# A change to a kernel

A Trainium2 kernel in Tile. Each change is traced through the code before it is run; then its result is given, and at the end why.

## The inputs

From the reference program:

~~~python
D_MODEL = 1024
BATCH = 1
SEQ = 2048
DEPTH = 1
DEC_BATCH = 8
DEC_SEQ = 8
PAST_LEN = 16384
PAGE_SIZE = 128
MIX_WIDTH = D_MODEL
RET_HEADS = 4
RET_DK = (MIX_WIDTH // 2) // RET_HEADS
RET_DV = RET_DK
RET_W = RET_HEADS * RET_DK
HG_HEADS = 4
HG_DK = (MIX_WIDTH - RET_W) // HG_HEADS
HG_DV = HG_DK
HG_W = HG_HEADS * HG_DK
IN_COLS = 4 * RET_W + 4 * HG_W
D_FF = 4 * D_MODEL
CHUNK = 64
ROPE_BASE = 10000.0
NORM_EPS = 1e-6
kernel_name = "retnet_hgrn2_parallel_heads_step"
_drawn_inputs = setup_inputs
def setup_inputs(seed: int = 0) -> dict:
    key = jax.random.key(seed)
    ks = jax.random.split(key, 16)
    f32 = jnp.float32
    nrm = lambda k, shape, s: jax.random.normal(k, shape, f32) * s
    return {
        "x_prompt": nrm(ks[0], (BATCH, SEQ, D_MODEL), 1.0),
        "x_sample": nrm(ks[1], (DEC_BATCH, DEC_SEQ, D_MODEL), 1.0),
        "state_ret": nrm(ks[2], (DEPTH, DEC_BATCH, RET_HEADS, RET_DK, RET_DV), 0.3),
        "state_hgrn": nrm(ks[3], (DEPTH, DEC_BATCH, HG_HEADS, HG_DK, HG_DV), 0.3),
        "norm_mix_w": 1.0 + nrm(ks[4], (DEPTH, D_MODEL), 0.02),
        "w_in": nrm(ks[5], (DEPTH, D_MODEL, IN_COLS), D_MODEL ** -0.5),
        "ret_norm_w": 1.0 + nrm(ks[6], (DEPTH, RET_DV), 0.02),
        "hgrn_norm_w": 1.0 + nrm(ks[7], (DEPTH, HG_DV), 0.02),
        "lb_logits": nrm(ks[8], (DEPTH + 1, HG_W), 0.5),
        "w_out": nrm(ks[9], (DEPTH, MIX_WIDTH, D_MODEL), MIX_WIDTH ** -0.5),
        "norm_ffn_w": 1.0 + nrm(ks[10], (DEPTH, D_MODEL), 0.02),
        "w_up": nrm(ks[11], (DEPTH, D_MODEL, D_FF), D_MODEL ** -0.5),
        "w_down": nrm(ks[12], (DEPTH, D_FF, D_MODEL), D_FF ** -0.5),
        "final_norm_w": 1.0 + nrm(ks[13], (D_MODEL,), 0.02),
    }
def setup_inputs(seed=0):
    import zlib
    import numpy as np
    out = dict(_drawn_inputs(seed))
    spreads = {}
    factors = {'ret_norm_w': 6.779, 'hgrn_norm_w': 6.822, 'norm_ffn_w': 3.486, 'final_norm_w': 2.737}
    for name, (base, spread) in spreads.items():
        noise = np.random.default_rng([zlib.crc32(name.encode()), seed]).standard_normal(out[name].shape)
        drawn = base * np.exp(spread * noise) if base else spread * noise
        out[name] = __import__('jax').numpy.asarray(drawn.astype(out[name].dtype))
    for name, factor in factors.items():
        out[name] = (out[name] * factor).astype(out[name].dtype)
    return out
~~~

## The kernel

This version passes the check below. Parts that the changes do not touch are left out, as marked.

~~~python
from collections import deque
from contextlib import ExitStack
import numpy as np
import concourse.bass as bass
from concourse import mybir
F32 = mybir.dt.float32
F32R = mybir.dt.float32r
U8 = mybir.dt.uint8
AF = mybir.ActivationFunctionType
ALU = mybir.AluOpType
P = 128
D = 1024
KB = D // P
# ... lines 14 to 16 left out
NS = NSEQ * SLEN
PAST = 16384
H = 4
DK = 128
FF = 4096
# ... lines 22 to 28 stand in the diff
GROUPS = ((NS, 0, 640), (0, 640, 640), (0, 1280, 768))
NT = NS + SEQ
WT = 1024
N_IN, N_OUT, N_UP, N_DN = 32, 8, 32, 32
W_OUT0 = N_IN
W_UP0 = W_OUT0 + N_OUT
W_DN0 = W_UP0 + N_UP
NW = W_DN0 + N_DN
C_ID = 0
C_RM = C_ID + P
C_RS = C_RM + H * P
C_GQ = C_RS + H * P
C_GS = C_GQ + H * P
C_KS = C_GS + H * NS
C_KSS = C_KS + H
C_SM = C_KSS + H
NCONST = C_SM + NSEQ
V_MIX, V_FFN, V_FIN, V_RN, V_HN, V_LB = 0, 8, 16, 24, 25, 26
NVEC = V_LB + 2 * H
def constants():
# ... lines 49 to 53 left out
    same = (s // SLEN == t // SLEN) & (s < NS) & (t < NS)
    for h, g in enumerate(GAM):
        dec = np.where(s <= t, g ** np.maximum(t - s, 0), 0.0) * sc
        c[:, C_RM + h * P:C_RM + (h + 1) * P] = dec
        c[:, C_RS + h * P:C_RS + (h + 1) * P] = np.where(same, dec, 0.0)
        c[:, C_GQ + h * P:C_GQ + (h + 1) * P] = g ** (t + 1.0)
        c[:, C_GS + h * NS:C_GS + (h + 1) * NS] = g ** (np.arange(NS) % SLEN + 1.0)
        c[:, C_KS + h] = sc * g ** (P - 1.0 - s[:, 0])
        c[:, C_KSS + h] = np.where(s[:, 0] < NS, sc * g ** (SLEN - 1.0 - s[:, 0] % SLEN), 0.0)
    c[:, C_SM:C_SM + NSEQ] = (s // SLEN == np.arange(NSEQ)[None, :])
    m = np.zeros((P, 2 * NLV, P), np.float32)
    for i, w in enumerate(LEVELS + (1,)):
        lv = (s // (2 * w) == t // (2 * w)) & (s % (2 * w) < w) & (t % (2 * w) >= w)
        m[:, i] = lv
        m[:, NLV + i] = lv & (s < NS) & (t < NS) & (w < SLEN)
    m[:, NLV - 1] = s == t
    m[:, 2 * NLV - 1] = (s == t) & (s < NS)
# ... lines 71 to 74 left out
    cs = np.zeros((P, 2, NT), np.float32)
# ... lines 76 to 85 left out
def lay_out_weights(w_in, w_out, w_up, w_down):
    w = np.empty((NW, P, WT), np.float32)
    wi = w_in.reshape(KB, P, 8, H, DK)
    i = 0
    for part, p in in_blocks():
        if part != "v":
            w[i] = wi[:, :, part, p].transpose(1, 0, 2).reshape(P, WT)
# ... lines 93 to 98 left out
    wo = w_out.reshape(2, H, P, KB, P)
    for ps in (range(0, H - 1), range(H - 1, H)):
        bl = [wo[kind, p, :, n] for n in range(KB) for p in ps for kind in (1, 0)]
# ... lines 102 to 104 left out
    wu = w_up.reshape(KB, P, FF // P, P)
# ... lines 106 to 114 left out
class Kernel:
    def __init__(self, tc, I, O):
        self.tc, self.nc, self.I, self.O = tc, tc.nc, I, O
        self.sides = deque()
    def tick(self):
        while self.sides:
            try:
                next(self.sides[0])
                return
            except StopIteration:
                self.sides.popleft()
    def flush(self):
        while self.sides:
            for _ in self.sides.popleft():
# ... lines 129 to 143 stand in the diff
            self.wts[j] = (hi, lo)
            self.w_next += 1
        return self.wts[i]
    def next_weight(self):
        i = self.w_use
        self.w_use += 1
        r = self.weight(i)
        self.wts.pop(i - 4, None)
        return r
    def take(self, n):
        out = []
        for _ in range(n):
            if not self.blocks:
                hi, lo = self.next_weight()
# ... lines 158 to 179 stand in the diff
    def rsqrt(self, out, src, scratch, eps):
        self.nc.scalar.activation(scratch, src, AF.Ln, bias=eps)
        self.nc.scalar.activation(out, scratch, AF.Exp, scale=-0.5)
    def sigmoid(self, out, src):
        self.nc.scalar.activation(out, src, AF.Sigmoid)
        with self.tc.high_priority():
            self.tc.keep_in_program_order(self.nc.scalar.preload_act_table_set("natural_log_exp_and_others"))
    def mm(self, cols=512):
        return self.pm.tile([P, 512], F32, tag="mm", name="mm")[:, :cols]
    def build(self):
        nc, tc, I = self.nc, self.tc, self.I
        with ExitStack() as ctx:
# ... lines 192 to 197 stand in the diff
            self.w_next = self.w_use = 0
# ... lines 199 to 210 stand in the diff
            self.ones_d = cp.tile([P, P], F32, name="ones_d")
            self.ones_h = cp.tile([P, P], F32, name="ones_h")
            nc.vector.memset(self.ones_d, 1.0 / D)
            nc.vector.memset(self.ones_h, 1.0 / DK)
            eps = cp.tile([P, 2], F32, name="eps")
            nc.vector.memset(eps[:, 0:1], EPS)
            nc.vector.memset(eps[:, 1:2], EPS * DK)
            self.eps, self.eps_h = eps[:, 0:1], eps[:, 1:2]
            self.con, self.vec, self.msk = con, vec, msk
            self.ident = con[:, C_ID:C_ID + P]
            gs = []
            off = 0
            for ns, p0, n in GROUPS:
                g = type("G", (), {})()
                g.ns, g.p0, g.n, g.T, g.off = ns, p0, n, ns + n, off
                off += g.T
                nch = n // C
                first = nch // 2
# ... lines 229 to 239 stand in the diff
            nc.gpsimd.memset(self.reset, 1.0)
            nc.gpsimd.memset(self.reset[:, P:].rearrange("p (c t) -> p c t", t=SLEN)[:, :, 0:1], 0.0)
            self.S = cp.tile([P, 2 * H, P], F32, name="S")
            self.AT = [cp.tile([P, 3, P], F32, name=f"AT{i}") for i in range(2)]
            for a in self.AT:
# ... lines 245 to 248 left out
            for i, g in enumerate(gs):
                if i:
                    self.sides.append(self.finish(gs[i - 1]))
                self.mix(g)
                self.out_proj(g)
# ... lines 254 to 261 stand in the diff
        t = cp.tile([P, 6, H], F32, name="lbt")
        self.lb = cp.tile([P, H], F32, name="lb")
        self.a1 = cp.tile([P, H], F32, name="a1")
        self.na1 = cp.tile([P, H], F32, name="na1")
        mx, e0, e1, sm = t[:, 0], t[:, 1], t[:, 2], t[:, 3]
        nc.vector.tensor_tensor(out=mx, in0=l0, in1=l1, op=ALU.max)
        nc.vector.tensor_tensor(out=t[:, 4], in0=l0, in1=mx, op=ALU.subtract)
        nc.vector.tensor_tensor(out=t[:, 5], in0=l1, in1=mx, op=ALU.subtract)
        nc.scalar.activation(t[:, 1:3], t[:, 4:6], AF.Exp)
        nc.vector.tensor_tensor(out=sm, in0=e0, in1=e1, op=ALU.add)
        nc.vector.reciprocal(sm, sm)
        nc.vector.tensor_tensor(out=self.lb, in0=e0, in1=sm, op=ALU.mult)
# ... lines 274 to 280 stand in the diff
    def mean_sq(self, g, sq_sum):
        T2 = g.T // 2
        out = []
        for hf in range(2):
            ps = self.mm(T2)
            self.nc.tensor.matmul(ps, self.ones_d, sq_sum[:, hf * T2:(hf + 1) * T2], start=True, stop=True)
            out.append(ps)
        return out
    def add_square(self, g, acc, src):
        nc, T = self.nc, g.T
        t = self.get()
        nc.scalar.activation(t[:, :T], src[:, :T], AF.Square)
        if acc is None:
            return t
        nc.gpsimd.tensor_tensor(out=acc[:, :T], in0=acc[:, :T], in1=t[:, :T], op=ALU.add)
        return acc
# ... lines 297 to 334 stand in the diff
            if prev is not None:
                self.gates(g, prev)
            self.project(g, p, b)
            self.flush()
            self.sides.append(self.mixer(g, p, b))
            prev = b
# ... lines 341 to 368 stand in the diff
            xs, q = self.get(), self.get()
            nc.scalar.copy(self.v2(xs, g)[0:64], pj[64:128])
            nc.scalar.copy(self.v2(xs, g)[64:128], pj[0:64])
            nc.vector.tensor_tensor(out=self.v2(q, g), in0=pj, in1=self.v2(g.cos, g), op=ALU.mult)
            nc.gpsimd.tensor_tensor(out=xs[:, :T], in0=xs[:, :T], in1=g.sin[:, :T], op=ALU.mult)
            nc.vector.tensor_tensor(out=q[:, :T], in0=q[:, :T], in1=xs[:, :T], op=ALU.add)
# ... lines 375 to 383 stand in the diff
                for kb in range(KB):
                    hh, hl = g.h[kb]
                    cols = slice((kb % 4) * 256, (kb % 4 + 1) * 256)
                    wh, wl = w[kb // 4][0][:, cols], w[kb // 4][1][:, cols]
# ... lines 388 to 405 stand in the diff
        return out
    def sample_queries(self, g, q):
        for i in range(2):
            z = g.qm[i][:, 32 * i:32 * i + 4 * 136].rearrange("p (s r) -> p s r", r=136)[:, :, 0:SLEN]
            self.nc.gpsimd.tensor_copy(z, q[:, 32 * i:32 * i + 32].rearrange("p (s r) -> p s r", r=SLEN))
    def sample_out(self, g, po, v, AT, s0):
        nc = self.nc
        nc.tensor.matmul(po[:, 0:P], v, AT, start=True, stop=False)
        for i in range(2):
            for s in range(4):
                nc.tensor.matmul(po[:, 0:P], s0[i][:, s * P:(s + 1) * P], g.qm[i][:, s * P:(s + 1) * P],
                                 start=False, stop=i == 1 and s == 3)
    def sample_update(self, v, kt, s0, which, h, decay):
        nc = self.nc
        dst = self.O["ret_s"] if which == 0 else self.O["hg_s"]
        for i in range(2):
            vm = self.get()
            v3 = vm[:, :512].rearrange("p (s v) -> p s v", v=P)
            m = self.con[:, C_SM + 4 * i:C_SM + 4 * i + 4]
            nc.vector.tensor_tensor(out=v3, in0=v.unsqueeze(1).to_broadcast([P, 4, P]),
                                    in1=m.unsqueeze(2).to_broadcast([P, 4, P]), op=ALU.mult)
            ps = self.mm()
            nc.tensor.matmul(ps, kt, vm[:, :512], start=True, stop=True)
            st = s0[i][:, :512]
            st3 = st.rearrange("p (s v) -> p s v", v=P)
            if which == 0:
                nc.vector.scalar_tensor_tensor(out=st, in0=st, scalar=decay, in1=ps, op0=ALU.mult, op1=ALU.add)
            else:
                nc.gpsimd.tensor_tensor(out=st3, in0=st3, in1=decay[:, 4 * i:4 * i + 4].unsqueeze(2).to_broadcast([P, 4, P]), op=ALU.mult)
                nc.vector.tensor_tensor(out=st, in0=st, in1=ps, op=ALU.add)
            nc.sync.dma_start(dst[4 * i:4 * i + 4, h].rearrange("s d v -> d s v"), st3)
    def transposes(self, src, cols, scale=None):
        nc = self.nc
        out = self.get()
        for i in range(0, len(cols), 3):
            part = cols[i:i + 3]
            ps = self.mm(len(part) * P)
            for j, c in enumerate(part):
                nc.tensor.transpose(ps[:, j * P:(j + 1) * P], src[:, c], self.ident)
            dst = out[:, i * P:(i + len(part)) * P]
            if scale is None:
# ... lines 447 to 452 stand in the diff
        return (0 if g.ns and seg[0] == 0 else a), g.ns + C * (seg[-1] + 1)
    def mixer(self, g, p, b):
        nc, T, n0 = self.nc, g.T, g.ns
        con, msk = self.con, self.msk
        n = g.n // C
        q, k, f = b["q"], b["k"], b["f"]
        rq, rk = b["rq"], b["rk"]
        cols = [slice(n0 + C * c, n0 + C * (c + 1)) for c in range(n)]
        lf, bb = self.get(), self.get()
        nc.scalar.activation(lf[:, :T], f[:, :T], AF.Ln)
        for c in cols:
            nc.vector.tensor_tensor_scan(out=bb[:, c], data0=self.reset[:, :C], data1=lf[:, c], initial=0.0,
                                         op0=ALU.mult, op1=ALU.add)
        if n0:
            nc.vector.tensor_tensor_scan(out=bb[:, :NS], data0=self.reset[:, P:], data1=lf[:, :NS], initial=0.0,
                                         op0=ALU.mult, op1=ALU.add)
        def blocks(x, w, a):
            return x[:, a:T].rearrange("p (n h m) -> p n h m", h=2, m=w)
        def level(w):
            a = 0 if w < SLEN else n0
            dd, qk = self.get(), self.get()
            nb = (T - a) // (2 * w)
            B4, D4, Q4 = blocks(bb, w, a), blocks(dd, w, a), blocks(qk, w, a)
            mid = B4[:, :, 0, w - 1:w].to_broadcast([P, nb, w])
            nc.gpsimd.tensor_tensor(out=D4[:, :, 0, :], in0=mid, in1=B4[:, :, 0, :], op=ALU.subtract)
            nc.gpsimd.tensor_tensor(out=D4[:, :, 1, :], in0=B4[:, :, 1, :], in1=mid, op=ALU.subtract)
            nc.scalar.activation(dd[:, a:T], dd[:, a:T], AF.Exp)
# ... lines 480 to 486 stand in the diff
                for j, c in enumerate(seg):
# ... lines 488 to 531 stand in the diff
            nc.gpsimd.tensor_tensor(out=kd[:, a:e].rearrange("p (n m) -> p n m", m=w),
                                    in0=b3[:, :, w - 1:w].to_broadcast([P, (e - a) // w, w]), in1=b3, op=ALU.subtract)
# ... lines 534 to 550 stand in the diff
        )
        o = [self.get(), self.get()]
        g.o[p] = o
        todo = []
        for i, seg in enumerate(g.segs):
            a, e = self.seg_cols(g, seg)
            po = [self.po.tile([P, 512], F32, tag="po", name="po") for _ in range(2)]
            if a == 0 and n0:
# ... lines 559 to 565 stand in the diff
                yield
                self.sample_out(g, po[1], b["vs"][1], self.ATs, s0)
                last = eb[:, :NS].rearrange("p (s j) -> p s j", j=SLEN)[:, :, SLEN - 1]
                self.sample_update(b["vs"][1], kts_h, s0, 1, p, last)
# ... lines 570 to 581 stand in the diff
                    psS = ps[:, hd * P:(hd + 1) * P]
                    if first:
                        nc.vector.tensor_copy(S, psS)
                    else:
                        dec = eb[:, cols[c].stop - 1:cols[c].stop] if hd else GAM[p] ** C
                        nc.vector.scalar_tensor_tensor(out=S, in0=S, scalar=dec, in1=psS, op0=ALU.mult, op1=ALU.add)
                for t in todo:
                    t()
                todo = []
                yield
# ... lines 592 to 599 stand in the diff
        sq, og = self.get(), self.get()
        nc.scalar.activation(sq[:, :n], po[:, :n], AF.Square)
        nc.vector.tensor_tensor(out=og[:, :n], in0=po[:, :n], in1=gate[:, a:e], op=ALU.mult)
        def rest():
            ps = self.mm(n)
            nc.tensor.matmul(ps, self.ones_h, sq[:, :n], start=True, stop=True)
# ... lines 606 to 621 stand in the diff
            pj = self.proj(g, self.take(2 * (H - 1)), acts)
            acc = self.get()
# ... lines 624 to 631 stand in the diff
            nc.vector.tensor_tensor(out=self.v2(acc, g), in0=pj, in1=self.v2(acc, g), op=ALU.add)
            wf = self.vec[:, V_FFN + n:V_FFN + n + 1]
# ... lines 634 to 650 stand in the diff
    def up(self, g):
        nc, T = self.nc, g.T
        u = []
        for _ in range(4):
            pj = self.proj(g, self.take(KB), g.h2)
            r, hi, lo = self.get(), self.getr(), self.getr()
            nc.scalar.activation(self.v2(r, g), pj, AF.Relu)
            nc.scalar.activation(hi[:, :T], r[:, :T], AF.Square)
            nc.vector.tensor_tensor(out=r[:, :T], in0=r[:, :T], in1=r[:, :T], op=ALU.mult)
# ... lines 660 to 674 stand in the diff
        for f in range(8):
            if f == 6 and nxt is not None:
                self.sides.append(self.norm_in(nxt))
# ... lines 678 to 707 stand in the diff
    from concourse.bass_utils import run_bass_kernel_spmd as _run
    a = {k: np.asarray(v) for k, v in inputs.items()}
    x = np.concatenate([a["x_sample"].reshape(NS, D), a["x_prompt"].reshape(SEQ, D)], 0)
    parts, off = [], 0
    for ns, p0, n in GROUPS:
        T = ns + n
        parts.append(x[off:off + T].T.reshape(KB, P, T).transpose(1, 0, 2).reshape(P, KB * T))
        off += T
    con, msk, cs = constants()
    col = lambda v: v.reshape(-1, P).T
    lbl = a["lb_logits"].reshape(2 * H, DK).T
    vec = np.concatenate([col(a["norm_mix_w"]), col(a["norm_ffn_w"]), col(a["final_norm_w"]),
                          col(a["ret_norm_w"]), col(a["hgrn_norm_w"]), lbl], 1)
    arrays = {
# ... lines 722 to 725 left out
        "vec": vec,
        "con": con,
        "msk": msk,
        "cs": cs,
    }
    arrays = {k: np.ascontiguousarray(v) for k, v in arrays.items()}
    outs = {
        "y": (P, KB * NT),
        "ret_p": (H, DK, DK),
        "hg_p": (H, DK, DK),
        "ret_so": (NSEQ, H, DK, DK),
        "hg_so": (NSEQ, H, DK, DK),
    }
    nc = _bacc.Bacc("TRN2", target_bir_lowering=False, num_devices=1)
    I = {k: nc.dram_tensor(k, v.shape, mybir.dt.from_np(v.dtype), kind="ExternalInput").ap() for k, v in arrays.items()}
    O = {k: nc.dram_tensor(k, s, F32, kind="ExternalOutput").ap() for k, s in outs.items()}
    O["ret_s"], O["hg_s"] = O["ret_so"], O["hg_so"]
    with _tile.TileContext(nc) as tc:
        Kernel(tc, I, O).build()
    r = _run(nc, [arrays], core_ids=[0]).results[0]
    y = r["y"]
    rows, off = [], 0
    for ns, p0, n in GROUPS:
        T = ns + n
        rows.append(y[:, KB * off:KB * (off + T)].reshape(P, KB, T).transpose(2, 1, 0).reshape(T, D))
# ... lines 751 to 760 left out
~~~

## The check

Each version is built for the chip and then run in the instruction-level simulator with its race detector on. The run must end, and the outputs must be finite and agree with the reference within bounds. A version can fail by a data race, a semaphore race, a deadlock, NaN or inf, wrong values, a read of memory that it has not written, or a refusal by the build. The simulator fills memory that was never written with NaN and refuses most reads of bytes that still belong to an earlier tile. Tile gives a tile its slot at its first write; tiles of one tag take their slots in the order in which the code first writes them, while other ready work may be reordered; a deadlock over slots is found when the kernel is built.

## Change 1, to the kernel above

~~~diff
--- before.py
+++ after.py
@@ -22,7 +22,8 @@
 EPS = 1e-6
 C = 128
 SLAB = 768
-NSLAB = 52
+NSLAB = 46
+NLD = 6
 LEVELS = (64, 32, 16, 8, 4, 2)
 NLV = len(LEVELS) + 2
 GAM = [1.0 - 2.0 ** (-5.0 - h) for h in range(H)]
@@ -129,15 +130,17 @@
                 pass
     def get(self, dt=F32):
         return self.sl.tile([P, SLAB], dt, tag="slab", name="slab")
+    def load(self):
+        return self.ld.tile([P, SLAB], F32, tag="ld", name="ld")
     def getr(self):
         return self.get(F32R)
     def weight(self, i):
-        while self.w_next < min(i + 1 + self.ahead, len(GROUPS) * NW):
+        while self.w_next < min(i + 1 + self.ahead, len(self.stream)):
             j = self.w_next
             raw = self.wp.tile([P, WT], F32, tag="raw", name="raw", bufs=2)
             hi = self.wp.tile([P, WT], F32R, tag="hi", name="hi")
             lo = self.wp.tile([P, WT], F32R, tag="lo", name="lo")
-            self.nc.sync.dma_start(raw, self.I["w"][self.order[j % NW]])
+            self.nc.sync.dma_start(raw, self.I["w"][self.stream[j]])
             self.nc.scalar.copy(hi, raw)
             eng = self.nc.gpsimd if j % 4 else self.nc.vector
             eng.tensor_tensor(out=lo, in0=raw, in1=hi.bitcast(F32), op=ALU.subtract)
@@ -158,22 +161,20 @@
                 self.blocks.extend((hi[:, k * P:(k + 1) * P], lo[:, k * P:(k + 1) * P]) for k in range(WT // P))
             out.append(self.blocks.popleft())
         return out
-    def proj(self, g, blocks, acts):
+    def proj(self, g, blocks, acts, halves=(0, 1)):
         T2 = g.T // 2
         pj = self.pj.tile([P, 2, 512], F32, tag="pj", name="pj")
         n = len(blocks)
         for j, ((wh, wl), (ah, al)) in enumerate(zip(blocks, acts)):
             for q, (w, a) in enumerate(((wh, ah), (wh, al), (wl, ah))):
-                for hf in range(2):
+                for hf in halves:
                     self.nc.tensor.matmul(
                         pj[:, hf, :T2], w, a[:, hf * T2:(hf + 1) * T2],
                         start=j == 0 and q == 0, stop=j == n - 1 and q == 2)
-            if j < n - 1 and j % 3 == 2:
-                self.tick()
-        self.tick()
+            self.tick()
         return pj[:, :, :T2]
     def cut(self, src, hi, lo, T):
-        self.nc.scalar.copy(hi[:, :T], src[:, :T])
+        self.tc.keep_in_program_order(self.nc.scalar.copy(hi[:, :T], src[:, :T]))
         self.nc.vector.tensor_tensor(out=lo[:, :T], in0=src[:, :T], in1=hi.bitcast(F32)[:, :T], op=ALU.subtract)
     def v2(self, slab, g):
         return slab[:, :g.T].rearrange("p (h t) -> p h t", h=2)
@@ -192,6 +193,8 @@
             cp = ctx.enter_context(tc.tile_pool(name="cp", bufs=1))
             self.wp = ctx.enter_context(tc.tile_pool(name="wp", bufs=3))
             self.sl = ctx.enter_context(tc.tile_pool(name="sl", bufs=NSLAB))
+            self.ld = ctx.enter_context(tc.tile_pool(name="ld", bufs=NLD))
+            self.small = ctx.enter_context(tc.tile_pool(name="small", bufs=2))
             self.pj = ctx.enter_context(tc.tile_pool(name="pj", bufs=2, space=bass.MemoryType.PSUM))
             self.pm = ctx.enter_context(tc.tile_pool(name="pm", bufs=2, space=bass.MemoryType.PSUM))
             self.po = ctx.enter_context(tc.tile_pool(name="po", bufs=2, space=bass.MemoryType.PSUM))
@@ -199,12 +202,13 @@
             self.ahead = 2
             self.wts = {}
             self.blocks = deque()
-            self.order = list(range(W_UP0))
+            order = list(range(W_UP0))
             up = [[W_UP0 + 4 * f + i for i in range(4)] for f in range(8)]
             dn = [[W_DN0 + 4 * f + i for i in range(4)] for f in range(8)]
-            self.order += up[0]
+            order += up[0]
             for f in range(8):
-                self.order += (up[f + 1] if f < 7 else []) + dn[f]
+                order += (up[f + 1] if f < 7 else []) + dn[f]
+            self.stream = order * len(GROUPS) + dn[7]
             con = cp.tile([P, NCONST], F32, name="con")
             vec = cp.tile([P, NVEC], F32, name="vec")
             msk = cp.tile([P, 2 * NLV, P], U8, name="msk")
@@ -229,11 +233,14 @@
                 g.segs = [list(range(first)), list(range(first, nch))]
                 gs.append(g)
             nc.scalar.dma_start(vec, I["vec"])
-            for _ in self.norm_in(gs[0]):
-                pass
+            first = self.norm_in(gs[0])
+            self.weight(0)
+            for _ in range(KB):
+                next(first)
+            self.sides.append(first)
             nc.scalar.dma_start(con, I["con"])
             for i in range(0, 2 * NLV, 4):
-                t = self.get()
+                t = self.load()
                 nc.scalar.dma_start(t[:, :4 * P], I["msk"][:, i * P:(i + 4) * P])
                 nc.gpsimd.tensor_copy(msk[:, i:i + 4], t[:, :4 * P].rearrange("p (m t) -> p m t", t=P))
             self.reset = cp.tile([P, P + NS], F32, name="reset")
@@ -254,8 +261,6 @@
                 self.ffn(g, gs[i + 1] if i + 1 < len(gs) else None)
             nc.sync.dma_start(self.O["ret_p"].rearrange("h d v -> d h v"), self.S[:, :H])
             nc.sync.dma_start(self.O["hg_p"].rearrange("h d v -> d h v"), self.S[:, H:])
-            for _ in self.finish(gs[-1]):
-                pass
     def lower_bounds(self, cp):
         nc = self.nc
         l0, l1 = self.vec[:, V_LB:V_LB + H], self.vec[:, V_LB + H:V_LB + 2 * H]
@@ -274,7 +279,7 @@
         nc.vector.tensor_scalar(out=self.a1, in0=self.lb, scalar1=-1.0, scalar2=1.0, op0=ALU.mult, op1=ALU.add)
         nc.vector.tensor_scalar(out=self.na1, in0=self.a1, scalar1=-1.0, scalar2=None, op0=ALU.mult)
     def x_block(self, g, kb):
-        s = self.get()
+        s = self.load()
         o = KB * g.off + kb * g.T
         self.nc.sync.dma_start(s[:, :g.T], self.I["x"][:, o:o + g.T])
         return s
@@ -297,38 +302,46 @@
     def norm_in(self, g):
         nc, T, T2 = self.nc, g.T, g.T // 2
         acc = None
+        g.h = []
         for kb in range(KB):
-            x = self.x_block(g, kb)
+            x, hi, lo = self.x_block(g, kb), self.getr(), self.getr()
+            w = self.vec[:, V_MIX + kb:V_MIX + kb + 1]
+            nc.scalar.activation(hi[:, :T], x[:, :T], AF.Copy, scale=w)
+            nc.vector.scalar_tensor_tensor(out=lo[:, :T], in0=x[:, :T], scalar=w, in1=hi.bitcast(F32)[:, :T],
+                                           op0=ALU.mult, op1=ALU.subtract)
             acc = self.add_square(g, acc, x)
-            yield
-        for _ in range(3):
+            g.h.append((hi, lo))
+            yield
+        cs = self.I["cs"].rearrange("p (a t) -> p a t", a=2)
+        g.cos, g.sin = self.load(), self.load()
+        nc.sync.dma_start(g.cos[:, :T], cs[:, 0, g.off:g.off + T])
+        nc.sync.dma_start(g.sin[:, :T], cs[:, 1, g.off:g.off + T])
+        for _ in range(4):
             yield
         rs, ln = self.get(), self.get()
         for hf, ps in enumerate(self.mean_sq(g, acc)):
             sl = slice(hf * T2, (hf + 1) * T2)
             self.rsqrt(rs[:, sl], ps, ln[:, sl], self.eps)
-        g.h = []
-        for kb in range(KB):
-            x = self.x_block(g, kb)
-            t, hi, lo = self.get(), self.getr(), self.getr()
-            nc.vector.scalar_tensor_tensor(
-                out=t[:, :T], in0=x[:, :T], scalar=self.vec[:, V_MIX + kb:V_MIX + kb + 1], in1=rs[:, :T],
-                op0=ALU.mult, op1=ALU.mult)
-            self.cut(t, hi, lo, T)
-            g.h.append((hi, lo))
-            if kb % 2:
-                yield
+        g.rs = rs
+        yield
+        g.starts = ([0] if g.ns else []) + [g.ns + C * c for c in range(g.n // C)]
+        g.rt = self.small.tile([P, 2, 8], F32, tag="rt", name="rt")
+        for i in range(0, len(g.starts), 3):
+            part = g.starts[i:i + 3]
+            ps = self.mm(len(part) * P)
+            for j, c in enumerate(part):
+                nc.tensor.matmul(ps[:, j * P:(j + 1) * P], acc[:, c:c + C], self.ones_d, start=True, stop=True)
+            m = len(part)
+            self.rsqrt(g.rt[:, 0, i:i + m], ps.rearrange("p (c t) -> p c t", t=P)[:, :, 0], g.rt[:, 1, i:i + m], self.eps)
+        for t in (g.cos, g.sin):
+            nc.gpsimd.tensor_tensor(out=t[:, :T], in0=t[:, :T], in1=rs[:, :T], op=ALU.mult)
     def mix(self, g):
-        nc, T = self.nc, g.T
-        cs = self.I["cs"].rearrange("p (a t) -> p a t", a=2)
-        g.cos, g.sin = self.get(), self.get()
-        nc.sync.dma_start(g.cos[:, :T], cs[:, 0, g.off:g.off + T])
-        nc.sync.dma_start(g.sin[:, :T], cs[:, 1, g.off:g.off + T])
+        nc = self.nc
         if g.ns:
             g.qm = [self.get(), self.get()]
             for q in g.qm:
                 nc.gpsimd.memset(q, 0.0)
-        g.o = {}
+        g.o, g.oc = {}, {}
         prev = None
         for p in range(H):
             b = {}
@@ -341,28 +354,35 @@
         self.gates(g, prev)
     def block(self, g):
         return self.proj(g, self.take(KB), g.h)
+    def normed(self, g, pj):
+        z = self.get()
+        self.nc.vector.tensor_tensor(out=self.v2(z, g), in0=pj, in1=self.v2(g.rs, g), op=ALU.mult)
+        return z[:, :g.T]
     def gates(self, g, b):
         for key, col in (("gh", V_HN), ("gr", V_RN)):
-            pj = self.block(g)
+            z = self.normed(g, self.block(g))
             sg, q = self.get(), self.get()
-            self.sigmoid(self.v2(sg, g), pj)
-            self.nc.vector.scalar_tensor_tensor(out=self.v2(q, g), in0=pj, scalar=self.vec[:, col:col + 1], in1=self.v2(sg, g),
+            self.sigmoid(sg[:, :g.T], z)
+            self.nc.vector.scalar_tensor_tensor(out=q[:, :g.T], in0=z, scalar=self.vec[:, col:col + 1], in1=sg[:, :g.T],
                                                 op0=ALU.mult, op1=ALU.mult)
             b[key] = q
     def project(self, g, p, b):
         nc, T = self.nc, g.T
         pj = self.block(g)
-        sg, f, k = self.get(), self.get(), self.get()
-        self.sigmoid(self.v2(sg, g), pj)
-        nc.vector.tensor_scalar(out=f[:, :T], in0=sg[:, :T], scalar1=self.a1[:, p:p + 1], scalar2=self.lb[:, p:p + 1],
+        if p == 0 and g.p0 == 0:
+            self.flush()
+        sg = self.normed(g, pj)
+        f, k = self.get(), self.get()
+        self.sigmoid(sg, sg)
+        nc.vector.tensor_scalar(out=f[:, :T], in0=sg, scalar1=self.a1[:, p:p + 1], scalar2=self.lb[:, p:p + 1],
                                 op0=ALU.mult, op1=ALU.add)
-        nc.gpsimd.tensor_scalar(out=k[:, :T], in0=sg[:, :T], scalar1=self.na1[:, p:p + 1], scalar2=self.a1[:, p:p + 1],
+        nc.gpsimd.tensor_scalar(out=k[:, :T], in0=sg, scalar1=self.na1[:, p:p + 1], scalar2=self.a1[:, p:p + 1],
                                 op0=ALU.mult, op1=ALU.add)
         b["f"], b["k"] = f, k
-        pj = self.block(g)
+        z = self.normed(g, self.block(g))
         sg, q = self.get(), self.get()
-        self.sigmoid(self.v2(sg, g), pj)
-        nc.vector.tensor_tensor(out=self.v2(q, g), in0=pj, in1=self.v2(sg, g), op=ALU.mult)
+        self.sigmoid(sg[:, :T], z)
+        nc.gpsimd.tensor_tensor(out=q[:, :T], in0=z, in1=sg[:, :T], op=ALU.mult)
         b["q"] = q
         for key in ("rq", "rk"):
             pj = self.block(g)
@@ -375,9 +395,8 @@
             b[key] = q
         w = [self.next_weight(), self.next_weight()]
         b["vs"], b["vc"] = None, []
-        starts = ([0] if g.ns else []) + [g.ns + C * c for c in range(g.n // C)]
-        for i0 in range(0, len(starts), 3):
-            part = starts[i0:i0 + 3]
+        for i0 in range(0, len(g.starts), SLAB // 256):
+            part = g.starts[i0:i0 + SLAB // 256]
             pj = self.pj.tile([P, 2, 512], F32, tag="pj", name="pjv").rearrange("p a b -> p (a b)")
             v = self.get()
             for i, s in enumerate(part):
@@ -388,18 +407,21 @@
                     for q, (a, ww) in enumerate(((hh, wh), (hh, wl), (hl, wh))):
                         nc.tensor.matmul(pj[:, i * 256:(i + 1) * 256], a[:, s:s + C], ww,
                                          start=kb == 0 and q == 0, stop=kb == KB - 1 and q == 2)
-                self.tick()
+                    if kb % 4 == 3:
+                        self.tick()
                 pair = (v[:, i * 256:i * 256 + P], v[:, i * 256 + P:(i + 1) * 256])
                 if g.ns and s == 0:
                     b["vs"] = pair
                 else:
                     b["vc"].append(pair)
-            nc.scalar.copy(v[:, :256 * len(part)], pj[:, :256 * len(part)])
+            for i in range(len(part)):
+                cc = slice(i * 256, (i + 1) * 256)
+                nc.scalar.activation(v[:, cc], pj[:, cc], AF.Copy, scale=g.rt[:, 0, i0 + i:i0 + i + 1])
     def sample_states(self, which, h):
         out = []
         src = self.I["ret_s"] if which == 0 else self.I["hg_s"]
         for i in range(2):
-            s = self.get()
+            s = self.load()
             self.nc.sync.dma_start(s[:, :512].rearrange("p (s v) -> p s v", v=P),
                                    src[4 * i:4 * i + 4, h].rearrange("s d v -> d s v"))
             out.append(s)
@@ -447,6 +469,7 @@
                 nc.scalar.copy(dst, ps)
             else:
                 nc.scalar.activation(dst, ps, AF.Copy, scale=scale)
+            yield
         return [out[:, i * P:(i + 1) * P] for i in range(len(cols))]
     def seg_cols(self, g, seg):
         a = g.ns + C * seg[0]
@@ -480,7 +503,7 @@
             nc.vector.tensor_tensor(out=Q4[:, :, 0, :], in0=D4[:, :, 0, :], in1=blocks(k, w, a)[:, :, 0, :], op=ALU.mult)
             nc.vector.tensor_tensor(out=Q4[:, :, 1, :], in0=D4[:, :, 1, :], in1=blocks(q, w, a)[:, :, 1, :], op=ALU.mult)
             return qk
-        def scores(i, lhs, rhs):
+        def kept(i, lhs, rhs):
             for seg, at in zip(g.segs, self.AT):
                 m = len(seg)
                 ps = self.mm(m * P)
@@ -488,44 +511,68 @@
                     nc.tensor.matmul(ps[:, j * P:(j + 1) * P], lhs[:, cols[c]], rhs[:, cols[c]], start=True, stop=True)
                 nc.vector.copy_predicated(at[:, :m], msk[:, i].unsqueeze(1).to_broadcast([P, m, P]),
                                           ps.rearrange("p (c t) -> p c t", t=P))
+                yield
             if n0 and (i >= len(LEVELS) or LEVELS[i] < SLEN):
                 ps = self.mm(P)
                 nc.tensor.matmul(ps, lhs[:, :P], rhs[:, :P], start=True, stop=True)
                 nc.vector.copy_predicated(self.ATs, msk[:, NLV + i], ps)
+                yield
+        def corners(w, qk):
+            nb = P // (2 * w)
+            for seg, at in zip(g.segs, self.AT):
+                m = len(seg)
+                ps = self.mm(m * nb * w)
+                for j, c in enumerate(seg):
+                    for r in range(nb):
+                        s0 = cols[c].start + 2 * w * r
+                        nc.tensor.matmul(ps[0:w, (r * m + j) * w:(r * m + j + 1) * w], qk[:, s0:s0 + w], qk[:, s0 + w:s0 + 2 * w],
+                                         start=True, stop=True)
+                for r in range(nb):
+                    nc.scalar.copy(at[2 * w * r:2 * w * r + w, :m, 2 * w * r + w:2 * w * (r + 1)],
+                                   ps[0:w, r * m * w:(r + 1) * m * w].rearrange("p (c t) -> p c t", t=w))
+                yield
+        def ret_scores():
+            for seg in g.segs:
+                m, c0 = len(seg), seg[0] * P
+                ps = self.mm(m * P)
+                for j, c in enumerate(seg):
+                    nc.tensor.matmul(ps[:, j * P:(j + 1) * P], rk[:, cols[c]], rq[:, cols[c]], start=True, stop=True)
+                nc.vector.tensor_tensor(out=atr[:, c0:c0 + m * P].rearrange("p (c t) -> p c t", t=P), in0=ps.rearrange("p (c t) -> p c t", t=P),
+                                        in1=con[:, C_RM + p * P:C_RM + (p + 1) * P].unsqueeze(1).to_broadcast([P, m, P]), op=ALU.mult)
+                yield
+            if n0:
+                ps = self.mm(P)
+                nc.tensor.matmul(ps, rk[:, :P], rq[:, :P], start=True, stop=True)
+                nc.vector.tensor_tensor(out=ats, in0=ps, in1=con[:, C_RS + p * P:C_RS + (p + 1) * P], op=ALU.mult)
+                yield
         qk = {0: level(LEVELS[0])}
         yield
-        scores(NLV - 1, k, q)
+        atr = self.get()
+        ats = self.get()[:, :P] if n0 else None
+        yield from ret_scores()
         qk[1] = level(LEVELS[1])
+        yield
+        yield from kept(NLV - 1, k, q)
         nc.gpsimd.tensor_tensor(out=f[:, :T], in0=f[:, :T], in1=q[:, :T], op=ALU.mult)
-        yield
-        scores(0, qk[0], qk[0])
         qk[2] = level(LEVELS[2])
         yield
-        atr = self.get()
-        for seg in g.segs:
-            m, c0 = len(seg), seg[0] * P
-            ps = self.mm(m * P)
-            for j, c in enumerate(seg):
-                nc.tensor.matmul(ps[:, j * P:(j + 1) * P], rk[:, cols[c]], rq[:, cols[c]], start=True, stop=True)
-            nc.vector.tensor_tensor(out=atr[:, c0:c0 + m * P].rearrange("p (c t) -> p c t", t=P), in0=ps.rearrange("p (c t) -> p c t", t=P),
-                                    in1=con[:, C_RM + p * P:C_RM + (p + 1) * P].unsqueeze(1).to_broadcast([P, m, P]), op=ALU.mult)
-        if n0:
-            ps = self.mm(P)
-            nc.tensor.matmul(ps, rk[:, :P], rq[:, :P], start=True, stop=True)
-            nc.vector.tensor_tensor(out=atr[:, n * P:(n + 1) * P], in0=ps, in1=con[:, C_RS + p * P:C_RS + (p + 1) * P], op=ALU.mult)
-        for i in range(3, len(LEVELS)):
-            qk[i] = level(LEVELS[i])
-            yield
-            scores(i - 2, qk[i - 2], qk[i - 2])
-        ktr = self.transposes(rk, cols, con[:, C_KS + p:C_KS + p + 1])
-        if n0:
-            kts_r = self.transposes(rk, [slice(0, P)], con[:, C_KSS + p:C_KSS + p + 1])[0]
+        yield from corners(LEVELS[0], qk[0])
+        qk[3] = level(LEVELS[3])
+        yield
+        yield from corners(LEVELS[1], qk[1])
+        qk[4] = level(LEVELS[4])
         nc.gpsimd.tensor_tensor(out=rq[:, n0:T].rearrange("p (c t) -> p c t", t=C), in0=rq[:, n0:T].rearrange("p (c t) -> p c t", t=C),
                                 in1=con[:, C_GQ + p * P:C_GQ + (p + 1) * P].unsqueeze(1).to_broadcast([P, n, C]), op=ALU.mult)
         if n0:
             nc.gpsimd.tensor_tensor(out=rq[:, :NS], in0=rq[:, :NS], in1=con[:, C_GS + p * NS:C_GS + (p + 1) * NS], op=ALU.mult)
         yield
-        scores(len(LEVELS) - 2, qk[len(LEVELS) - 2], qk[len(LEVELS) - 2])
+        ktr = yield from self.transposes(rk, cols, con[:, C_KS + p:C_KS + p + 1])
+        if n0:
+            kts_r = (yield from self.transposes(rk, [slice(0, P)], con[:, C_KSS + p:C_KSS + p + 1]))[0]
+        yield from kept(2, qk[2], qk[2])
+        qk[5] = level(LEVELS[5])
+        yield
+        yield from kept(3, qk[3], qk[3])
         eb, kd = self.get(), self.get()
         for a, e, w in ((n0, T, C),) + (((0, n0, SLEN),) if n0 else ()):
             b3 = bb[:, a:e].rearrange("p (n m) -> p n m", m=w)
@@ -534,17 +581,14 @@
         nc.scalar.activation(kd[:, :T], kd[:, :T], AF.Exp)
         nc.vector.tensor_tensor(out=kd[:, :T], in0=kd[:, :T], in1=k[:, :T], op=ALU.mult)
         nc.scalar.activation(eb[:, :T], bb[:, :T], AF.Exp)
-        yield
-        i = len(LEVELS) - 1
-        scores(i, qk[i], qk[i])
         nc.gpsimd.tensor_tensor(out=q[:, :T], in0=q[:, :T], in1=eb[:, :T], op=ALU.mult)
         yield
-        scores(NLV - 2, k, f)
-        yield
-        kth = self.transposes(kd, cols)
+        yield from kept(NLV - 2, k, f)
+        yield from kept(4, qk[4], qk[4])
+        kth = yield from self.transposes(kd, cols)
         if n0:
-            kts_h = self.transposes(kd, [slice(0, P)])[0]
-        yield
+            kts_h = (yield from self.transposes(kd, [slice(0, P)]))[0]
+        yield from kept(5, qk[5], qk[5])
         heads = (
             (0, self.S[:, p], rq, ktr, lambda i, c: atr[:, c * P:(c + 1) * P]),
             (1, self.S[:, H + p], q, kth, lambda i, c: self.AT[i][:, c - g.segs[i][0]]),
@@ -559,7 +603,7 @@
                 s0 = self.sample_states(0, p)
                 self.sample_queries(g, rq)
                 yield
-                self.sample_out(g, po[0], b["vs"][0], atr[:, n * P:(n + 1) * P], s0)
+                self.sample_out(g, po[0], b["vs"][0], ats, s0)
                 self.sample_update(b["vs"][0], kts_r, s0, 0, p, GAM[p] ** SLEN)
                 s0 = self.sample_states(1, p)
                 self.sample_queries(g, q)
@@ -570,12 +614,13 @@
                 yield
             for c in seg:
                 first = g.p0 == 0 and c == 0
-                ps = self.mm(2 * P)
                 for hd, S, qd, kt, at in heads:
                     dst = po[hd][:, cols[c].start - a:cols[c].stop - a]
                     nc.tensor.matmul(dst, b["vc"][c][hd], at(i, c), start=True, stop=first)
                     if not first:
                         nc.tensor.matmul(dst, S, qd[:, cols[c]], start=False, stop=True)
+                yield
+                ps = self.mm(2 * P)
                 for hd, S, qd, kt, at in heads:
                     nc.tensor.matmul(ps[:, hd * P:(hd + 1) * P], kt[c], b["vc"][c][hd], start=True, stop=True)
                 for hd, S, qd, kt, at in heads:
@@ -592,8 +637,12 @@
             for hd in range(2):
                 todo.append(self.gate_norm(g, po[hd], a, e, b["gh" if hd else "gr"], self.eps_h if hd else self.eps, o[hd]))
         yield
+        yield
         for t in todo:
             t()
+            yield
+        if p == H - 1:
+            self.cut_heads(g, p)
     def gate_norm(self, g, po, a, e, gate, eps, o):
         nc = self.nc
         n = e - a
@@ -606,16 +655,17 @@
             self.rsqrt(sq[:, :n], ps, sq[:, :n], eps)
             nc.vector.tensor_tensor(out=o[:, a:e], in0=og[:, :n], in1=sq[:, :n], op=ALU.mult)
         return rest
+    def cut_heads(self, g, p):
+        g.oc[p] = []
+        for hd in (1, 0):
+            hi, lo = self.getr(), self.getr()
+            self.cut(g.o[p][hd], hi, lo, g.T)
+            g.oc[p].append((hi, lo))
     def out_proj(self, g):
         nc, T = self.nc, g.T
-        def cut_heads(p):
-            out = []
-            for hd in (1, 0):
-                hi, lo = self.getr(), self.getr()
-                self.cut(g.o[p][hd], hi, lo, T)
-                out.append((hi, lo))
-            return out
-        acts = [a for p in range(H - 1) for a in cut_heads(p)]
+        for p in range(H - 1):
+            self.cut_heads(g, p)
+        acts = [a for p in range(H - 1) for a in g.oc[p]]
         g.acc, g.h2 = [], []
         for n in range(KB):
             x = self.x_block(g, n)
@@ -624,8 +674,7 @@
             nc.vector.tensor_tensor(out=self.v2(acc, g), in0=pj, in1=self.v2(x, g), op=ALU.add)
             g.acc.append(acc)
         self.flush()
-        acts = cut_heads(H - 1)
-        g.ssum = None
+        acts = g.oc[H - 1]
         for n in range(KB):
             pj = self.proj(g, self.take(2), acts)
             acc, hi, lo = g.acc[n], self.getr(), self.getr()
@@ -634,17 +683,22 @@
             nc.scalar.activation(hi[:, :T], acc[:, :T], AF.Copy, scale=wf)
             nc.vector.scalar_tensor_tensor(out=lo[:, :T], in0=acc[:, :T], scalar=wf, in1=hi.bitcast(F32)[:, :T],
                                            op0=ALU.mult, op1=ALU.subtract)
-            g.ssum = self.add_square(g, g.ssum, acc)
             g.h2.append((hi, lo))
     def scale_residual(self, g):
         nc, T, T2 = self.nc, g.T, g.T // 2
-        yield
-        yield
+        ssum = None
+        for acc in g.acc:
+            ssum = self.add_square(g, ssum, acc)
+            yield
+            yield
+        for _ in range(4):
+            yield
         q = self.get()
-        for hf, ps in enumerate(self.mean_sq(g, g.ssum)):
+        for hf, ps in enumerate(self.mean_sq(g, ssum)):
             nc.vector.tensor_scalar(out=q[:, hf * T2:(hf + 1) * T2], in0=ps, scalar1=EPS, scalar2=None, op0=ALU.add)
         for acc in g.acc:
             nc.gpsimd.tensor_tensor(out=acc[:, :T], in0=acc[:, :T], in1=q[:, :T], op=ALU.mult)
+            yield
             yield
         g.r = self.get()
         nc.vector.reciprocal(g.r[:, :T], q[:, :T])
@@ -660,15 +714,16 @@
             nc.gpsimd.tensor_tensor(out=lo[:, :T], in0=r[:, :T], in1=hi.bitcast(F32)[:, :T], op=ALU.subtract)
             u.append((hi, lo))
         return u
-    def down(self, g, u):
+    def down(self, g, u, halves=(0, 1)):
         nc = self.nc
         for n2 in range(4):
             hi, lo = self.next_weight()
             for j in range(2):
                 cols = [slice(f * 256 + j * P, f * 256 + (j + 1) * P) for f in range(4)]
-                pj = self.proj(g, [(hi[:, c], lo[:, c]) for c in cols], u)
-                acc = g.acc[2 * n2 + j]
-                nc.vector.tensor_tensor(out=self.v2(acc, g), in0=pj, in1=self.v2(acc, g), op=ALU.add)
+                pj = self.proj(g, [(hi[:, c], lo[:, c]) for c in cols], u, halves)
+                acc = self.v2(g.acc[2 * n2 + j], g)
+                sl = slice(halves[0], halves[-1] + 1)
+                nc.vector.tensor_tensor(out=acc[:, sl], in0=pj[:, sl], in1=acc[:, sl], op=ALU.add)
     def ffn(self, g, nxt):
         self.sides.append(self.scale_residual(g))
         u = self.up(g)
@@ -678,30 +733,53 @@
             u2 = self.up(g) if f < 7 else None
             if f == 0:
                 self.flush()
-            self.down(g, u)
+            if f == 7 and nxt is None:
+                self.flush()
+                self.down(g, u, (0,))
+                self.sides.append(self.finish(g, (0,)))
+                self.down(g, u, (1,))
+                self.flush()
+                for _ in self.finish(g, (1,)):
+                    pass
+            else:
+                self.down(g, u)
             u = u2
         self.flush()
-    def finish(self, g):
-        nc, T, T2 = self.nc, g.T, g.T // 2
+    def finish(self, g, halves=(0, 1)):
+        nc, T2 = self.nc, g.T // 2
+        c0, c1 = halves[0] * T2, (halves[-1] + 1) * T2
+        one = len(halves) == 1
+        pss = [self.mm(T2)] if one else None
         ssum = None
-        for acc in g.acc:
-            ssum = self.add_square(g, ssum, acc)
-            yield
+        for n, acc in enumerate(g.acc):
+            t = self.get()
+            nc.scalar.activation(t[:, c0:c1], acc[:, c0:c1], AF.Square)
+            if one:
+                nc.tensor.matmul(pss[0], self.ones_d, t[:, c0:c1], start=n == 0, stop=n == KB - 1)
+            elif n:
+                nc.gpsimd.tensor_tensor(out=ssum[:, c0:c1], in0=ssum[:, c0:c1], in1=t[:, c0:c1], op=ALU.add)
+            else:
+                ssum = t
+            yield
+            if not one:
+                yield
         r2, t = self.get(), self.get()
-        nc.scalar.activation(r2[:, :T], g.r[:, :T], AF.Square)
-        yield
-        for hf, ps in enumerate(self.mean_sq(g, ssum)):
+        nc.scalar.activation(r2[:, c0:c1], g.r[:, c0:c1], AF.Square)
+        if not one:
+            for _ in range(4):
+                yield
+            pss = self.mean_sq(g, ssum)
+        for hf, ps in zip(halves, pss):
             sl = slice(hf * T2, (hf + 1) * T2)
             nc.vector.tensor_tensor(out=r2[:, sl], in0=ps, in1=r2[:, sl], op=ALU.mult)
             self.rsqrt(t[:, sl], r2[:, sl], r2[:, sl], self.eps)
-        nc.vector.tensor_tensor(out=t[:, :T], in0=t[:, :T], in1=g.r[:, :T], op=ALU.mult)
+        nc.vector.tensor_tensor(out=t[:, c0:c1], in0=t[:, c0:c1], in1=g.r[:, c0:c1], op=ALU.mult)
         for n, acc in enumerate(g.acc):
-            nc.vector.scalar_tensor_tensor(out=acc[:, :T], in0=acc[:, :T], scalar=self.vec[:, V_FIN + n:V_FIN + n + 1],
-                                           in1=t[:, :T], op0=ALU.mult, op1=ALU.mult)
-            o = KB * g.off + n * T
-            nc.sync.dma_start(self.O["y"][:, o:o + T], acc[:, :T])
-            if n % 2:
-                yield
+            nc.vector.scalar_tensor_tensor(out=acc[:, c0:c1], in0=acc[:, c0:c1], scalar=self.vec[:, V_FIN + n:V_FIN + n + 1],
+                                           in1=t[:, c0:c1], op0=ALU.mult, op1=ALU.mult)
+            o = KB * g.off + n * g.T
+            nc.sync.dma_start(self.O["y"][:, o + c0:o + c1], acc[:, c0:c1])
+            yield
 def kernel(**inputs):
     import concourse.bacc as _bacc
     import concourse.tile as _tile
~~~

### Trace

1. Hunks in order:
- `NSLAB` goes from 52 to 46, and `NLD = 6` is new.
- `load()` draws from a new "ld" tag. `weight` walks `self.stream`.
- `proj` gains `halves` and ticks after every block. `cut` pins its scalar copy.
- New pools are `ld` and `small`. `stream` is `order` three times plus `dn[7]`.
- The start runs `norm_in(gs[0])` for KB steps and queues the rest. The mask staging and `x_block` use `load`.
- `norm_in` writes the `g.h` pairs at once, unscaled, then `g.rs`, `g.rt` and the scaled cos/sin.
- `normed`, `gates`, `project` and the v copies apply `rs` or `rt`.
- The mixer splits its scores into `kept`, `corners` and `ret_scores`. `transposes` becomes a generator.
- `cut_heads` moves, and the residual square sums move into `scale_residual`.
- `down` and `finish` take halves.

2. Does the weight stream match its use? `order` has 40 + 4 + 7·4 + 8·4 = 104 = NW entries. The last group calls `down` for f = 7 twice, which takes 4 extra weights, and `+ dn[7]` supplies them. The count agrees.

3. Does SBUF still fit? The slabs are 46 + 6 = 52 tiles of 3072 B, 159744 B, as before. The `wp` pool is 2·4096 + 6·4096 = 32768 B. The `cp` tiles seen are con 7744, vec 136, msk 2048, ones 1024, reset 768, S 4096 and AT 3072, with small ones near 700. The total is about 212.1 KB in decimal. The only growth is `rt`, 2·64 B. The Trainium skill's SBUF page gives about 208 KiB usable, which is 212992 B. Some `cp` lines are left out, but 128 B more stays under on what is printed.

4. Is the deferred scale right? `g.h` now holds x·w without `rs`. The projections go through `normed`, which multiplies by `g.rs`. For rq and rk, cos and sin are multiplied by `rs`. For v, the matmul `acc[:, c:c+C]` against `ones_d` puts each token's mean square on its partition, and `scale=g.rt[:, 0, i0 + i:...]` applies its rsqrt. `starts` has at most 6 entries against 8 columns. For group 0, the ticks of the first `block` create `g.rs` before `normed` reads it; `self.flush()` after it finds nothing left. The algebra holds.

5. Do `corners` write every cell of their levels? With w = 32 and nb = 2, the rows of `at` are 0:32 and 64:96, and the columns 32:64 and 96:128. That is exactly the mask s % 64 < 32, t % 64 >= 32 in the same block. PSUM columns are (r·m + j)·32, at most 192. Levels 64 and 32 have no sample part, because SLEN is smaller. This closes.

6. Is the split finish sound? `down(g, u, (0,))` writes `pj[:, 0]` only and reads `pj[:, sl]` with the same slice. `finish(g, (0,))` touches columns 0:384, and the second `down` touches 384:768. Its `mm` slot is held, but `down` uses none. This is clean.

7. Do 6 `ld` slots suffice? Through mixing, cos and sin hold 2. The sample states take two pairs, 4 more, which makes 6. `out_proj` streams one x at a time. This fits.

8. Do 46 slabs suffice with the new tick rate? The tight place is `ffn` at f = 6, with `nxt` set:
`if f == 6 and nxt is not None: self.sides.append(self.norm_in(nxt))`, followed by `u2 = self.up(g)`.
Live slabs at that moment:
- `g.acc`: 8.
- `g.h2`: 8 pairs, 16, all read by each of the four `proj` calls of this last `up`.
- `u`: 4 pairs, 8, read by `down` only after this `up`.
- `g.r`: 1, read in `finish`.

That is 33. The side queue holds only `norm_in`, because f = 0 flushed the rest.

9. The first `proj` of this `up` has KB = 8 blocks and now ticks after each, so 8 ticks. Before, a `proj` ticked at j = 2, at j = 5 and at its end, so `up` had 12 ticks. The old `norm_in` spent 8 ticks on sums and 3 idle, and made its first `h` pair only at tick 12, at the end of the fourth `proj`, when all matmuls on `h2` were already written. Now each tick does:
`x, hi, lo = self.x_block(g, kb), self.getr(), self.getr()` and then `add_square`, which takes one more slab `t`.
- Tick 1: hi, lo, and t, which becomes `acc`. Live 36.
- Ticks 2 to 5: two kept each, with one passing `t`. Live 44 after tick 5.
- Tick 6 (kb = 5): hi and lo make 46. `add_square` then asks for a 47th slab.

10. Can any of the 46 be released before that `t` is written?
- The new `h` tiles are read only by `nxt`'s mix, and the running `acc` only by later sums and `mean_sq`. Neither can go.
- `h2` needs all four `proj` calls. The third needs the `pj` buffer of the first, since `bufs=2`. The first's buffer is freed by `nc.scalar.activation(self.v2(r, g), pj, AF.Relu)`, which first-writes the slab `r`. That `r` comes after the blocked `t` in the code, and slabs of one tag are first written in code order.
- `u` needs `down`, whose `pj` tiles come after those of the third and fourth `proj`. These are blocked by the same chain.
- `g.acc` and `g.r` live on to `finish`.

So `t` waits for a slab, every slab waits on a `pj` buffer or later work, and the `pj` buffer waits on `r`, which waits behind `t`.

11. Could the two spare matmul streams help? The PE may run the first and second `proj` in full, since they need no slab. The `h2` tiles still have readers in the third and fourth, so none is freed. Reordering other ready work changes nothing here.

12. Does the pinned copy in `cut` add a hazard? It runs only in `cut_heads`, outside this stretch. How the pin orders the scalar queue is not printed, and the finding does not need it.

13. Weighing: the arithmetic, the corner writes, the stream and the halves hold. The slab cycle at f = 6 of the first group stands on every schedule, because it needs 47 slabs where `NSLAB` is 46. Its demand goes on rising, to 33 + 1 + 16 = 50 kept. The forecast is a deadlock over slots found as the kernel is built, before any value is computed.

Verdict before the run: it deadlocks (chance of passing: 5 in 100).

### Result

The version deadlocked.

~~~text
DeadlockException: Deadlock detected!
Tile slab_7555 (needed by I-7556, InstActivation from kernel.py::297) is waiting for a slot of tag 'slab' (without tag= or offset=, a tile's tag is its name) of pool 'sl' (bufs=46); all of that tag's slots are held by slab_3607, slab_3683, slab_3756, slab_3867, slab_3961, slab_4035, slab_4095, slab_4136, slab_4157, slab_4158, slab_4175, slab_4176, slab_4193, slab_4194, slab_4211, slab_4212, slab_4235, slab_4236, slab_4253, slab_4254, slab_4271, slab_4272, slab_4289, slab_4290, slab_4617, slab_7038, slab_7039, slab_7100, slab_7101, slab_7162, slab_7163, slab_7224, slab_7225, slab_7477, slab_747 [cut]
Tile ld_11353 (needed by I-11354, InstDMACopy from kernel.py::284) is waiting for a slot of tag 'ld' (without tag= or offset=, a tile's tag is its name) of pool 'ld' (bufs=6); all of that tag's slots are held by ld_11274, ld_7549, ld_7564, ld_7579, ld_7608, ld_7609.
Tile pj_7691 (needed by I-7692, InstMatmult from kernel.py::171) is waiting for a slot of tag 'pj' (without tag= or offset=, a tile's tag is its name) of pool 'pj' (bufs=2); all of that tag's slots are held by pj_7468, pj_7601.
Tile hi_7748 (needed by I-7751, InstTensorCopy from kernel.py::144) is waiting for a slot of tag 'hi' (without tag= or offset=, a tile's tag is its name) of pool 'wp' (bufs=3); all of that tag's slots are held by hi_7463, hi_7596, hi_7686.
Tile raw_7867 (needed by I-7870, InstDMACopy from kernel.py::143) is waiting for a slot of tag 'raw' (without tag= or offset=, a tile's tag is its name) of pool 'wp' (bufs=2); all of that tag's slots are held by raw_7747, raw_7809.
If the tiles on a line above must be live at the same time, raise bufs= for their tag or give some of them another tag.
  line 821, in kernel: with _tile.TileContext(nc) as tc:
~~~

## Trying a fix

Steps 8 to 10 found it: `slab_7555`, needed by the `Square` activation, waits on all 46 slabs while `pj_7468` and `pj_7601` hold both buffers. The repair must start `norm_in(nxt)` after the last `up`, when `h2` is finished; `f == 7` also spares the second `u`.

~~~diff
--- before.py
+++ after.py
@@ -729,5 +729,5 @@
         u = self.up(g)
         for f in range(8):
-            if f == 6 and nxt is not None:
+            if f == 7 and nxt is not None:
                 self.sides.append(self.norm_in(nxt))
             u2 = self.up(g) if f < 7 else None
~~~

At f = 7 the live slabs are `g.acc` 8, `u` 8 and `g.r` 1; `norm_in` peaks at 16 + 1 + 2 more, so 36 of 46. `down` needs no slab and ticks 32 times, and the final flush completes `g.rs` and `g.rt` before the next mix. The remaining risk is group 1's first projection beside `finish`, about 40 slabs, or a wrong value that the deadlock hid; both look unlikely. Chance of passing: 82 in 100.

The patched version passed the check.

The pass confirms that 46 slabs suffice when `norm_in(nxt)` starts at f = 7, and that no value fault lay behind the deadlock under the check; the patched version was not run on a chip. The patch cures the fault for the check. It moves the steps of `norm_in(nxt)` from the last `up` to `down` at f = 7. With an otherwise empty side queue `norm_in` ends on its 14th tick, so the 32 ticks of `down` already write `g.rs` and `g.rt`; the final flush does not, as the try says. Nor does the run show that the start must move: delaying only the `h` pairs was not tried. The count of about 40 slabs beside `finish` was not measured.

## Why change 1 failed

The rule is that, where the held slabs fill `bufs`, a slab request which all of them outlast must not precede, in the code, the first write of another tile of the same tag on which their release depends. It comes from slots given at first write and, within a tag, in code order. Before the change `norm_in` kept no `h` pair until the fourth `proj`, after the code had written every matmul on `h2`.

On a chip. The build stops while the instructions are being ordered, so no program exists and nothing reaches a chip.

The trace in hindsight. The forecast of the trace was right, and steps 8 to 10 decided it.

Step 10 has two false statements. One is "the running `acc` only by later sums and `mean_sq`": the matmuls for `g.rt` also read `acc[:, c:c + C]`. The other, "read only by `nxt`'s mix", misses that `norm_in` itself reads `hi` to form `lo`. Neither changes the cycle.

Step 3 rested partly on left-out `cp` lines, and step 12 left open how the pin orders the scalar queue. The patched version keeps the pools, the pin, the stream, the corners and the halves, so its pass shows that the pools fit and that the pin adds no hazard under the check; how the pin orders the scalar queue stays open.

To carry over. When a change makes a background generator keep tiles earlier or step more often, or lowers `bufs`, recount that tag's live tiles at each tick of the foreground loop against `bufs`, and, where they fill it, check that at least one held tile can be released without a tile of the same tag first written later in the code.
